# A change to a kernel

A Trainium2 kernel in raw Bass. Each change is traced through the code before it is run; then its result is given, and at the end why.

## The inputs

From the reference program:

~~~python
D_MODEL = 2048
BATCH = 1
SEQ = 256
DEPTH = 2
N_MIXERS = 2
N_ATTN_LAYERS = (DEPTH + 1) // 2
N_CONV_LAYERS = DEPTH // 2
HEAD_DIM = 128
N_HEADS = D_MODEL // HEAD_DIM
N_KV_HEADS = 4
N_REP = N_HEADS // N_KV_HEADS
IDX_HEADS = 16
IDX_DIM = 64
TOPK_MAX = 256
Q_BLOCK = 128
CONV_WIDTH = 3
FFN_HIDDEN = int(math.ceil(8 * D_MODEL / 3 / 256) * 256)
ROPE_THETA = 10000.0
RMS_EPS = 1e-6
Q_COLS = N_HEADS * HEAD_DIM
KV_COLS = N_KV_HEADS * HEAD_DIM
QI_COLS = IDX_HEADS * IDX_DIM
ATTN_IN_COLS = Q_COLS + 2 * KV_COLS + QI_COLS + IDX_DIM + IDX_HEADS
ATTN_SPLITS = (Q_COLS, Q_COLS + KV_COLS, Q_COLS + 2 * KV_COLS,
               Q_COLS + 2 * KV_COLS + QI_COLS, Q_COLS + 2 * KV_COLS + QI_COLS + IDX_DIM)
kernel_name = "hybrid_dsa_shortconv_swiglu"
_drawn_inputs = setup_inputs
def setup_inputs(seed: int = 0) -> dict:
    key = jax.random.key(seed)
    ks = jax.random.split(key, 16)
    f32 = jnp.float32
    def w(k, shape, fan_in):
        return jax.random.normal(k, shape, f32) * (fan_in ** -0.5)
    def gain(k, shape):
        return 1.0 + 0.02 * jax.random.normal(k, shape, f32)
    na, nc = N_ATTN_LAYERS, N_CONV_LAYERS
    return {
        "x": jax.random.normal(ks[0], (BATCH, SEQ, D_MODEL), f32),
        "attn_norm": gain(ks[1], (na, D_MODEL)),
        "attn_w_in": w(ks[2], (na, D_MODEL, ATTN_IN_COLS), D_MODEL),
        "attn_q_norm": gain(ks[3], (na, HEAD_DIM)),
        "attn_k_norm": gain(ks[4], (na, HEAD_DIM)),
        "attn_w_out": w(ks[5], (na, N_HEADS * HEAD_DIM, D_MODEL), N_HEADS * HEAD_DIM),
        "conv_norm": gain(ks[6], (nc, D_MODEL)),
        "conv_w_in": w(ks[7], (nc, D_MODEL, 3 * D_MODEL), D_MODEL),
        "conv_w": w(ks[8], (nc, CONV_WIDTH, D_MODEL), CONV_WIDTH),
        "conv_w_out": w(ks[9], (nc, D_MODEL, D_MODEL), D_MODEL),
        "ffn_norm": gain(ks[10], (DEPTH, D_MODEL)),
        "ffn_w_gate": w(ks[11], (DEPTH, D_MODEL, FFN_HIDDEN), D_MODEL),
        "ffn_w_up": w(ks[12], (DEPTH, D_MODEL, FFN_HIDDEN), D_MODEL),
        "ffn_w_down": w(ks[13], (DEPTH, FFN_HIDDEN, D_MODEL), FFN_HIDDEN),
    }
def setup_inputs(seed=0):
    import zlib
    import numpy as np
    out = dict(_drawn_inputs(seed))
    spreads = {}
    factors = {'attn_q_norm': 8.0, 'attn_k_norm': 8.0, 'conv_norm': 2.828, 'ffn_norm': 3.277}
    for name, (base, spread) in spreads.items():
        noise = np.random.default_rng([zlib.crc32(name.encode()), seed]).standard_normal(out[name].shape)
        drawn = base * np.exp(spread * noise) if base else spread * noise
        out[name] = jnp.asarray(drawn.astype(out[name].dtype))
    for name, factor in factors.items():
        out[name] = (out[name] * factor).astype(out[name].dtype)
    return out
~~~

## The kernel

This version passes the check below. Parts that the changes do not touch are left out, as marked.

~~~python
from contextlib import ExitStack
import numpy as np
import concourse.bass as bass
from concourse import mybir
from concourse.alu_op_type import AluOpType as ALU
ACT = mybir.ActivationFunctionType
F32 = mybir.dt.float32
F32R = mybir.dt.float32r
AX_X = mybir.AxisListType.X
P = 128
TOK = 256
D = 2048
KT = D // P
HEADS, KV, REP, HD = 16, 4, 4, 128
IH, ID = 16, 64
F = 5632
FT = F // P
# ... lines 18 to 20 left out
DEEP = 8
SLOT = 1024
WIDE, NARROW = 512, 256
# ... lines 24 to 30 left out
S_AO = S_QKV + KV * 12
S_GU0 = S_AO + 4 * 8
S_DN0 = S_GU0 + (FT // 4) * 16
S_CV = S_DN0 + 4 * 22
S_CO = S_CV + 4 * 24
S_GU1 = S_CO + 4 * 8
S_DN1 = S_GU1 + (FT // 4) * 16
S_END = S_DN1 + 4 * 22
BLOCKS = FT // 4
def stage_at(n):
    return n % RING if n < S_AO else (n - S_AO) % DEEP
def landed(n, loop_slots=0, i=0):
    if n < S_AO:
        return 16 * (n // RING + 1) + 16 * (loop_slots // RING) * i
    sooner = S_AO // RING if stage_at(n) < RING else 0
    return 16 * (sooner + (n - S_AO) // DEEP + 1) + 16 * (loop_slots // DEEP) * i
def trunk(nc, x, attn_w_in, attn_w_out, conv_w_in, conv_w_out, w_gate, w_up, w_down,
          gains, head_gains, conv_taps, tables, mats, bounds, out):
    with ExitStack() as ctx:
        def sb(name, shape, dt=F32, stack=ctx):
            return stack.enter_context(nc.sbuf_tensor(name, shape, dt))
        def sem(name):
            return ctx.enter_context(nc.semaphore(name))
        stage = sb("stage", [P, DEEP, SLOT])
        w_hi = sb("w_hi", [P, RING, SLOT], F32R)
        w_lo = sb("w_lo", [P, RING, SLOT], F32R)
        xs = sb("xs", [P, KT, 2 * TOK], F32R)
# ... lines 58 to 67 left out
        t_raw = sb("t_raw", [P, 3, WIDE], stack=raw_part)
# ... lines 69 to 76 left out
        t_hi = sb("t_hi", [P, 3, WIDE], F32R, stack=in_ffn)
        t_lo = sb("t_lo", [P, 3, WIDE], F32R, stack=in_ffn)
# ... lines 79 to 117 left out
        part.close()
        whole = ExitStack()
# ... lines 120 to 127 stand in the diff
        b_part = sb("b_part", [P, 4, TOK], stack=conv_part)
        ytap = sb("ytap", [P, 4, TOK], stack=conv_part)
# ... lines 130 to 135 left out
        act_rows, gate_rows, b_rows, junk_rows = (by_rows(buf) for buf in (total, gated, b_part, square))
        scaled = total
        mixed = gated[:, 0:2, :].rearrange("p a (b t) -> p (a b) t", b=2)
        whole_hidden = total[:, 0:2, :]
        mixed_hidden = total[:, 2:4, :].rearrange("p a (b t) -> p (a b) t", b=2)
        sh = xs[:, KT // 2:, :].rearrange("p k (b t) -> p (k b) t", b=2)
        def f32(ap):
            return ap.bitcast(F32)
        ps = ctx.enter_context(nc.psum_tensor("ps", [P, 8, 512], F32))
# ... lines 145 to 152 left out
        loaded = [sem(f"loaded{i}") for i in range(DEEP)]
# ... lines 154 to 160 left out
        xs_ready = sem("xs_ready")
        res_added = sem("res_added")
        x_scaled = sem("x_scaled")
# ... lines 164 to 171 stand in the diff
        whole_made = sem("whole_made")
        rows_in = sem("rows_in")
        hidden_step = sem("hidden_step")
# ... lines 175 to 177 left out
        evicted = sem("evicted")
# ... lines 179 to 246 left out
        conv_step = sem("conv_step")
        conv_mixed_hi = sem("conv_mixed_hi")
# ... lines 249 to 263 left out
        def bcast(ap, tiles):
            return ap.unsqueeze(1).to_broadcast([P, tiles, ap.shape[1]])
# ... lines 266 to 272 left out
        def merged(*steps):
            out = {}
            for part_steps in steps:
                for at, some in part_steps.items():
                    out[at] = out.get(at, []) + some
            return out
        X_BANKS = (2, 6)
        STREAM_BANKS = ((0, 2), (2, 4), (0, 2))
        QI_BANKS = ((0, 2), (2, 4))
# ... lines 282 to 291 stand in the diff
        TAIL_PAIRS = 3
        DOWN_SLOTS = (*((j // 2, j % 2) for j in range(FT - 2 * TAIL_PAIRS)),
                      *((kp, side) for side in range(2) for kp in range(FT // 2 - TAIL_PAIRS, FT // 2)))
        DOWN_EVICTS = 4
        CONV_FORMS = (4, 6, 2)
        FORM_SLOTS = (7, 13, 19, 25, 31)
        TAKE_SLOT = 41
        CONV_UNITS = 4
        LAYER_EVICTS = EVICTS * (BLOCKS + CONV_UNITS) + 2 * DOWN_EVICTS
        LAYER_UNITS = BLOCKS + 2 + CONV_UNITS
        CONV_PAIRS = ((4, 6), *((2, 4, 6),) * (CONV_UNITS - 1))
        CONV_MIXED = sum(map(len, CONV_PAIRS))
        FFN_MIXED, DN_MIXED = len(MIXED_PAIRS), len(DN_PAIRS)
        ALL_FFN_MIXED = (BLOCKS - 1) * FFN_MIXED + len(LAST_MIXED)
        LAYER_MIXED = ALL_FFN_MIXED + 2 * DN_MIXED + CONV_MIXED
        def mixed_of(i):
            return LAST_MIXED if isinstance(i, int) and i == BLOCKS - 1 else MIXED_PAIRS
# ... lines 309 to 316 left out
        def conv_mixed(i):
            return ALL_FFN_MIXED + 2 * DN_MIXED + sum(map(len, CONV_PAIRS[:i]))
        block = ctx.enter_context(nc.Block())
        @block.sync
        def _(sp):
            def load(n, pos, rows_of, width, depth=RING):
# ... lines 323 to 325 left out
                dst = stage[:, pos, 0:k * width].rearrange("p (k n) -> p k n", k=k)
# ... lines 327 to 346 left out
            with sp.Fori(0, KV) as g:
                n = S_QKV + 12 * g
                for s in range(4):
                    rows4 = slice(s * 4 * P, (s + 1) * 4 * P)
                    sp.wait_ge(lo_done, n + s - (RING - 1))
                    dst = stage[:, s, :].rearrange("p (k n) -> p k n", k=4)
                    for side, arrived in ((0, loaded[s]), (1, v_loaded[s])):
                        src = w_in[rows4, D + side * KV * HD:][:, bass.ds(HD * g, HD)]
# ... lines 355 to 403 left out
        def _(pe):
            def stream(n, banks, width, tiles, moving, ready=None, count=P, place=0, after=None,
                       only=None, every=1):
                per = SLOT // width if width >= NARROW else 4
                step = width if width >= NARROW else count
# ... lines 409 to 508 left out
            def score_heads(i):
# ... lines 510 to 513 left out
                for h in range(4):
                    half = slice(ID * (h % 2), ID * (h % 2) + ID)
# ... lines 516 to 609 left out
            last = KV - 1
# ... lines 611 to 619 left out
            def turn_hidden(blocks):
                pe.wait_ge(hid_made, 2 * blocks + 2)
                turn_rows(act_rows, FFN_TURN).then_inc(hid_turned, 1)
            def product(bank, x_of, b_hi, b_lo, start, stop):
                hi, lo = x_of
                pe.matmul(ps[:, bank, :], hi, b_hi, start=start, stop=False)
                pe.matmul(ps[:, bank, :], hi, b_lo, start=False, stop=False)
# ... lines 627 to 632 stand in the diff
                if form == 3:
                    return half(hs, 2 * kp, 1)
                return sh[:, 3 * s + form, 0:P], sh[:, 3 * s + form, P:TOK]
            def half_slot(slot, kk):
                cols = slice(kk * WIDE, (kk + 1) * WIDE)
                return w_hi[:, slot, cols], w_lo[:, slot, cols]
            def plain_slot(n, j, kp, side, pairs, operand, bank_free, p3_done=None):
# ... lines 640 to 650 left out
            def mixed_pair(n, kp, mixed_pairs, count, operand, mixed_operand, bank_free):
                s = mixed_pairs.index(kp)
                first, last = s == 0, s == len(mixed_pairs) - 1
                k1, k2 = 2 * kp, 2 * kp + 1
                g, u = 2 * kp % RING, (2 * kp + 1) % RING
                if first:
                    for bank in (P1, P5):
                        bank_free(bank)
                pe.wait_ge(lo_done, n + 2 * kp + 1)
                product(P1, half(operand, k1, 0), *half_slot(g, 0), first, last)
                product(P2, half(operand, k2, 0), *half_slot(g, 1), False, False).then_inc(slot_used, 1)
                pe.wait_ge(lo_done, n + 2 * kp + 2)
                product(P3, mixed_operand(kp, s, 2), *half_slot(u, 1), False, False)
                product(P5, mixed_operand(kp, s, 0), *half_slot(u, 0), first, last).then_inc(slot_used, 1)
# ... lines 665 to 673 stand in the diff
                    pe.wait_ge(p1_taken, LAYER_UNITS * layer + i + 1)
                else:
                    pe.wait_ge(evicted, ffn_evicts(layer, i) + EVICT_NO[bank])
            def evicted_of_down(layer, u, bank):
                if bank == P1:
                    pe.wait_ge(p1_taken, LAYER_UNITS * layer + BLOCKS + u + 1)
                elif bank in (P5, P6, P7):
                    pe.wait_ge(evicted, down_evicts(layer, u) + EVICT_NO[bank])
# ... lines 682 to 687 left out
            def ffn(layer, first, q):
                def free_at_first(bank):
                    if bank in (P2, P4):
                        pe.wait_ge(res_added, 4 * q - 1)
                    elif bank in (P1, P5):
                        pe.wait_ge(res_added, 4 * q)
                    elif bank in (P6, P7):
                        pe.wait_ge(x_scaled, 16 * layer + 16)
                def body(i, first_time):
                    n = first + 16 * i
                    def free_later(bank):
                        evicted_of_ffn(layer, i - 1, bank)
                        if bank in (P6, P7):
                            pe.wait_ge(hidden_ready, BLOCKS * layer + i)
                    bank_free = free_at_first if first_time else free_later
                    for kp in range(KT // 2):
                        if first_time and kp % 2 == 0:
                            pe.wait_ge(xs_ready, 4 * q + kp // 2 + 1)
                        if kp in mixed_of(i):
                            mixed_pair(n, kp, mixed_of(i), LAYER_MIXED * layer + FFN_MIXED * i, xs, x_mixed, bank_free)
                        else:
                            plain_slot(n, 2 * kp, kp, 0, KT // 2, xs, bank_free)
                            if kp == 1 and first_time:
                                turn_res(q, 3)
                            elif kp == 1:
                                turn_hidden(BLOCKS * layer + i - 1)
                            plain_slot(n, 2 * kp + 1, kp, 1, KT // 2, xs, bank_free)
                body(0, True)
                with pe.Fori(1, BLOCKS - 1) as i:
                    body(i, False)
                body(BLOCKS - 1, False)
            def down(layer, first):
                blocks = BLOCKS * (layer + 1)
                for u in range(2):
                    n = first + FT * u
                    def bank_free(bank):
                        if u:
                            evicted_of_down(layer, 0, bank)
                        else:
                            evicted_of_ffn(layer, BLOCKS - 1, bank)
                        if bank in (P6, P7):
                            if u == 0:
                                pe.wait_ge(hidden_ready, blocks)
                            elif layer == 0:
                                pe.wait_ge(xs_ready, 10)
                    if u == 0:
                        pe.wait_ge(hidden_ready, blocks - 1)
                    for j, (kp, side) in enumerate(DOWN_SLOTS):
                        if kp not in DN_PAIRS:
                            plain_slot(n, j, kp, side, FT // 2, hs, bank_free,
                                       half_made if u and layer and j == FT - 1 else None)
                        elif side == 0:
                            if u == 0:
                                pe.wait_ge(mixed_hidden_ready, DN_MIXED * layer + DN_PAIRS.index(kp) + 1)
                            mixed_pair(n, kp, DN_PAIRS, LAYER_MIXED * layer + ALL_FFN_MIXED + DN_MIXED * u, hs,
                                       hidden_mixed, bank_free)
                        if u == 0 and j == 2:
                            turn_hidden(blocks - 1)
                        if layer == 0 and u and j in (1, 3):
                            turn_res(2, j // 2)
# ... lines 748 to 756 left out
            for i in range(CONV_UNITS):
                n = S_CV + 24 * i
                def bank_free(bank):
                    if i == 0:
                        evicted_of_down(0, 1, bank)
                        if bank in (P6, P7):
                            pe.wait_ge(xs_ready, 12)
# ... lines 764 to 767 left out
                    else:
                        pe.wait_ge(evicted, conv_evicts(i - 1) + EVICT_NO[bank])
                for kp in range(KT // 2):
                    if i == 0 and kp % 2 == 0:
                        pe.wait_ge(xs_ready, 4 * 2 + kp // 2 + 1)
                    if kp in CONV_PAIRS[i]:
                        if i == 0:
# ... lines 775 to 781 stand in the diff
                    if kp < 2 and i == 0:
                        turn_res(2, 2 + kp)
                    elif kp == 0:
                        turn_b(i - 1)
                pe.wait_ge(evicted, conv_evicts(i) + EVICT_NO[P7])
                stream_rows(n + KT, (B_BANK, B_BANK + 1), KT, xs, after={2: [lambda: turn_z(i)]})
# ... lines 788 to 790 left out
            for j in range(4):
                if j == 0:
                    pe.wait_ge(evicted, conv_evicts(CONV_UNITS - 1) + EVICT_NO[P2])
# ... lines 794 to 799 left out
            ffn(1, S_GU1, 3)
            down(1, S_DN1)
        @block.scalar
        def _(act):
            def split(first, slots, per_loop=0, i=0, at=0, after_first=None):
# ... lines 805 to 811 stand in the diff
                        act.wait_ge(slot_used, n - (RING - 1))
                    nc.scalar.activation(w_hi[:, j % RING, :], stage[:, at, :], ACT.Copy).then_inc(hi_done, 1)
            def take_cross(banks, dst, n_done, sem_out, count=P):
                act.wait_ge(slot_used, n_done)
                b0, b1 = banks
                nc.scalar.activation(dst, ps[0:count, b0:b1, TOK:], ACT.Copy).then_inc(sem_out, 1)
# ... lines 818 to 821 left out
            def res_square(q, j):
                act.wait_ge(res_added, 4 * (q - 1) + (2 * (j // 2) + 2 if q == 2 else j + 1))
                act.wait_ge(res_squared, 4 + 8 * (q - 1) + 2 * j)
                for a in range(2):
                    nc.scalar.activation((act_rows if q == 2 else junk_rows)[:, a, :], res[:, a, WIDE * j:WIDE * (j + 1)], ACT.Square,
                                         accum_out=ss[:, q, a, j:j + 1]).then_inc(res_squared, 1)
            def res_high(q, j, bank=TURN_BANK):
                act.wait_ge(res_turned, 4 * q + j + 1)
                for m in range(4):
                    k = 4 * j + m
                    nc.scalar.activation(xs[:, k, 0:TOK], ps[:, bank + m // 2, TOK * (m % 2):TOK * (m % 2 + 1)],
                                         ACT.Copy, scale=gain[:, q, k:k + 1]).then_inc(res_hi, 1)
# ... lines 834 to 840 stand in the diff
                    nc.scalar.activation(scaled[:, m, :], ps[:, FFN_TURN + m // 2, TOK * (m % 2):TOK * (m % 2 + 1)],
# ... lines 842 to 850 stand in the diff
                                     scale=1.0 / D).then_inc(root_taken, 1)
            def steps_between(first, slots, steps, per_loop=0, i=0, at=0):
                for j in range(slots):
                    split(first, 1, per_loop, i, at + j)
                    for step in steps.get(j, ()):
                        step()
            act.dma_start(gain.ap(), gains).then_inc(in_gain, 16)
            act.wait_ge(in_gain, 16)
            for j in range(4):
                res_high(0, j, X_BANKS[j % 2])
                for n in (2 * j, 2 * j + 1):
                    act.wait_ge(loaded[n % RING], 16 * (n // RING + 1))
# ... lines 863 to 865 left out
                    nc.scalar.activation(w_hi[:, n % RING, 0:w], stage[:, n % RING, 0:w], ACT.Copy).then_inc(hi_done, 1)
# ... lines 867 to 947 left out
            def head_steps(p, at):
                steps = ([lambda: qkv_halves(p, 2)], [lambda: root_k(p), lambda: gain_q(p, 1), lambda: values(p)],
# ... lines 950 to 961 left out
            group(0, merged({0: [lambda: relu(1)], 3: [lambda: qi_halves(3)], 4: [lambda: relu(2)]},
                            kv_q01_steps(0), {7: [lambda: relu(3)]}))
            with act.Fori(1, KV) as g:
                group(g, merged(head_steps(g - 1, (1, 3, 5, 8, 11)), kv_q01_steps(g), {11: [lambda: out_high(g - 1)]}))
# ... lines 966 to 980 stand in the diff
                for a in range(2):
                    nc.scalar.activation(gate_rows[:, a, :], gate_rows[:, a, :], ACT.Silu,
                                         scale=rs[:, q, a:a + 1]).then_inc(silu_done, 1)
            def hidden_high(units, fb):
                act.wait_ge(hid_turned, units + 1)
                nc.scalar.activation(hs[:, bass.ds(4 * fb, 4), 0:TOK],
# ... lines 987 to 994 stand in the diff
                    split(first, 1, per_loop, i, j, None if s is None or j % 2 == 0 else count + s + 1)
                    if s is not None and j % 2:
                        if s == 0 and between is not None:
                            between()
                        mixed_high(count + s)
                    for step in steps.get(j, ()):
                        step()
            def ffn(layer, first, q):
                def unit_steps(i):
                    unit = LAYER_UNITS * layer + i
                    count = LAYER_MIXED * layer + FFN_MIXED * i
                    return {0: [lambda: take_p1(unit, first + 16 * i, mixed_of(i), count)], 2: [lambda: silu(layer, i, q)]}
                def unit(i, steps, between=None):
                    unit_slots(first, 16, mixed_of(i), LAYER_MIXED * layer + FFN_MIXED * i, steps, 16, i, between)
                def later_unit(i):
                    unit(i, unit_steps(i - 1), lambda: hidden_high(BLOCKS * layer + i - 1, i - 1))
                last = BLOCKS - 1
                unit(0, merged(norm_steps(q, 3), {10: [lambda: act.wait_ge(rs_ready, q)]}))
                with act.Fori(1, last) as i:
                    later_unit(i)
                later_unit(last)
                return merged(unit_steps(last), {6: [lambda: hidden_high(BLOCKS * layer + last, last)]})
# ... lines 1017 to 1023 left out
            def down(layer, first, before):
                def count(u):
                    return LAYER_MIXED * layer + ALL_FFN_MIXED + DN_MIXED * u
                def take(u):
                    return lambda: take_p1(LAYER_UNITS * layer + BLOCKS + u, first + FT * u, DN_PAIRS, count(u))
                forms = {at: [lambda s=s: hidden_forms_high(layer, s)] for s, at in enumerate(FORM_SLOTS)}
                unit_slots(first, FT, DN_PAIRS, count(0), merged(before, forms, {TAKE_SLOT: [take(0)]}))
                unit_slots(first + FT, FT, DN_PAIRS, count(1),
                           merged({TAKE_SLOT: [take(1)]}, {} if layer else two_norm_steps(0)))
                return merged(two_norm_steps(2), {9: [lambda: take_root(2)]})
# ... lines 1034 to 1037 left out
            def c_scale(i):
                act.wait_ge(evicted, conv_evicts(i) + EVICT_NO[P4])
                for a in range(2):
                    nc.scalar.activation(gate_rows[:, a, :], gate_rows[:, a, :], ACT.Copy,
                                         scale=rs[:, 2, a:a + 1]).then_inc(c_taken, 1)
# ... lines 1043 to 1049 stand in the diff
                    act.wait_ge(b_turned, i)
                for a in range(2):
                    nc.scalar.activation(b_rows[:, a, :], ps[:, B_BANK + a, :], ACT.Copy,
                                         scale=rs[:, 2, a:a + 1]).then_inc(b_taken, 1)
            def z_copy(i):
# ... lines 1055 to 1057 left out
                nc.scalar.activation(z[:, :, 2:TOK + 2],
                                     ps[:, TURN_BANK:TURN_BANK + 2, :].rearrange("p b (m t) -> p (b m) t", m=2),
                                     ACT.Copy).then_inc(z_copied, 1)
            def y_high(i):
                act.wait_ge(y_done, i + 1)
                nc.scalar.activation(hs[:, 4 * i:4 * i + 4, 0:TOK], y_full[:, :, :], ACT.Copy).then_inc(y_hi, 1)
            def b_steps(i):
                return {3: [lambda: b_take(i)], 6: [lambda: y_high(i)]}
            def conv(before):
                forms = {at: [lambda s=s: conv_forms_high(s, CONV_FORMS[s])] for s, at in enumerate((8, 10, 22))}
# ... lines 1068 to 1084 left out
        def _(dve):
# ... lines 1086 to 1107 left out
            def res_low(q, j, bank=TURN_BANK):
                for m in range(4):
                    k = 4 * j + m
                    dve.wait_ge(res_hi, 8 * q + 4 * j + 2 * (m // 2) + 2)
                    ins = nc.vector.scalar_tensor_tensor(
                        xs[:, k, TOK:], ps[:, bank + m // 2, TOK * (m % 2):TOK * (m % 2 + 1)], gain[:, q, k:k + 1],
                        f32(xs[:, k, 0:TOK]), ALU.mult, ALU.subtract)
                ins.then_inc(xs_ready, 1)
            def forms_low(q, j):
                dve.wait_ge(x_hi, 4 * (q // 2) + j + 1)
# ... lines 1118 to 1128 stand in the diff
                dve.wait_ge(mixed_step, step + 1)
# ... lines 1130 to 1140 stand in the diff
                dve.wait_ge(slot_used, n_done)
                b = ROW_BANKS[j % 2][0]
                now = res[:, :, WIDE * j:WIDE * (j + 1)]
                tt(now, now, ps[:, b:b + 2, :], ALU.add).then_inc(res_added, 1)
            def ss_sum(q):
                dve.wait_ge(res_squared, 4 + 8 * q)
                nc.vector.tensor_reduce(ssum[:, q, :], ss[:, q, :, :], AX_X, ALU.add).then_inc(ss_summed, 1)
            def rs_step(q):
                dve.wait_ge(root_taken, q)
# ... lines 1150 to 1157 stand in the diff
            def project(first, q, tiles, before):
                slots = tiles // 2
# ... lines 1160 to 1164 left out
            for j in range(4):
                res_low(0, j, X_BANKS[j % 2])
                for n in (2 * j, 2 * j + 1):
                    dve.wait_ge(hi_done, n + 1)
                    p, w = n % RING, START_WIDTHS[n % 2]
                    tt(w_lo[:, p, 0:w], stage[:, p, 0:w], f32(w_hi[:, p, 0:w]), ALU.subtract).then_inc(lo_done, 1)
            dve.wait_ge(in_small, 80)
            def ki_sum():
                dve.wait_ge(ki_cross, 1)
                tt(kiwi[0:80, :], ps[0:80, 4, 0:TOK], cross[0:80, 0, :], ALU.add).then_inc(qi_summed, 1)
# ... lines 1175 to 1297 left out
            def head_steps(p, at):
                steps = ([lambda: qkv_sum(p, 2)], [lambda: rope_k(p), lambda: sin_q(p, 0)],
# ... lines 1300 to 1314 left out
            steps_between(S_QKV + 12, 12, merged(
                kv_q01_steps(1), head_steps(0, (1, 3, 5, 6, 8, 11)),
                {2: [lambda: top_rounds((4, 5))], 4: [lambda: top_rounds((6,))],
                 5: [lambda: top_rounds((7,)), make_mask]}))
# ... lines 1319 to 1334 stand in the diff
            def take_up(at, n):
                dve.wait_ge(slot_used, n + KT)
                tt(act_rows, act_rows, ps[:, P3:P8 + 1, :], ALU.add).then_inc(evicted, 1)
                dve.wait_ge(evicted, at + 6)
            def hid(units, q):
                for a in range(2):
                    dve.wait_ge(silu_done, 2 * units + a + 1)
                    nc.vector.scalar_tensor_tensor(act_rows[:, a, :], act_rows[:, a, :], rs[:, q, a:a + 1],
                                                   gate_rows[:, a, :], ALU.mult, ALU.mult).then_inc(hid_made, 1)
            def hidden_low(units, fb):
                dve.wait_ge(hidden_hi, units + 1)
                tiles = bass.ds(4 * fb, 4)
# ... lines 1347 to 1368 stand in the diff
                    if s is not None and j % 2 == 0:
                        if s == 0 and ahead is not None:
                            ahead()
                        mix_weights(first, i, j, count + s)
# ... lines 1373 to 1379 left out
            def ffn(layer, first, q, before):
                done = BLOCKS * layer
                def unit_steps(i):
                    n = first + 16 * i
                    unit = LAYER_UNITS * layer + i
                    at = ffn_evicts(layer, i)
                    return {0: [lambda: take_mixed(unit, LAYER_MIXED * layer + FFN_MIXED * i + len(mixed_of(i)), at),
                                lambda: take_gate(n)],
                            1: [lambda: take_up(at, n)],
                            3: [lambda: hid(done + i, q)]}
                def unit(i, steps, ahead, between=None):
                    unit_slots(first, 16, mixed_of(i), LAYER_MIXED * layer + FFN_MIXED * i, steps, 16, i, ahead, between)
                def later_unit(i):
                    unit(i, unit_steps(i - 1), lambda: dve.wait_ge(hid_made, 2 * (done + i)),
                         lambda: hidden_low(done + i - 1, i - 1))
                last = BLOCKS - 1
                unit(0, before, lambda: dve.wait_ge(res_squared, 4 + 8 * q))
                with dve.Fori(1, last) as i:
                    later_unit(i)
                later_unit(last)
                return merged(unit_steps(last), {6: [lambda: hidden_low(done + last, last)]})
            def mix_hidden(layer, s):
                done = DN_MIXED * layer + s
                k1 = 2 * DN_PAIRS[s]
                dve.wait_ge(hid_turned, BLOCKS * (layer + 1))
                if done:
                    dve.wait_ge(mixed_hidden_ready, done)
                tt(whole_hidden, f32(hs[:, k1:k1 + 2, 0:TOK]), f32(hs[:, k1:k1 + 2, TOK:]), ALU.add).then_inc(whole_made, 1)
                dve.wait_ge(whole_made, done + 1)
                a11, a21 = (whole_hidden[:, 0, a * P:(a + 1) * P] for a in range(2))
                a12, a22 = (whole_hidden[:, 1, a * P:(a + 1) * P] for a in range(2))
                tt(mixed_hidden[:, 0, :], a21, a22, ALU.add).then_inc(hidden_step, 1)
                dve.wait_ge(hidden_step, 4 * done + 1)
# ... lines 1413 to 1419 stand in the diff
                tt(sh[:, 3 * s:3 * s + 3, P:TOK], mixed_hidden[:, 0:3, :], f32(sh[:, 3 * s:3 * s + 3, 0:P]), ALU.subtract)
                tt(hs[:, k1, TOK + P:], mixed_hidden[:, 3, :], f32(hs[:, k1, P:TOK]),
                   ALU.subtract).then_inc(mixed_hidden_ready, 1)
            def down(layer, first, before):
                done = LAYER_MIXED * layer + ALL_FFN_MIXED
# ... lines 1425 to 1431 left out
                def add_rows(u):
                    dve.wait_ge(evicted, down_evicts(layer, u) + DOWN_EVICTS)
                    for side, rows in enumerate((gate_rows, act_rows)):
                        tt(columns(u, side), columns(u, side), rows, ALU.add).then_inc(rows_in, 1)
# ... lines 1436 to 1446 left out
                forms = merged({at: [lambda s=s: mix_hidden(layer, s)] for s, at in enumerate(FORM_SLOTS)},
# ... lines 1448 to 1461 left out
            def z_mult(i):
                dve.wait_ge(c_taken, 2 * i + 2)
                for a in range(2):
                    nc.vector.scalar_tensor_tensor(act_rows[:, a, :], act_rows[:, a, :], rs[:, 2, a:a + 1],
                                                   gate_rows[:, a, :], ALU.mult, ALU.mult).then_inc(z_made, 1)
            def mix_conv(s, kp):
                k1 = 2 * kp
                dve.wait_ge(res_squared, 4 + 8 + 8)
                dve.wait_ge(xs_ready, 4 * 2 + kp // 2 + 1)
# ... lines 1471 to 1474 left out
                tt(whole_hidden, f32(xs[:, k1:k1 + 2, 0:TOK]), f32(xs[:, k1:k1 + 2, TOK:]), ALU.add).then_inc(conv_whole, 1)
                dve.wait_ge(conv_whole, s + 1)
                a11, a21 = (whole_hidden[:, 0, a * P:(a + 1) * P] for a in range(2))
                a12, a22 = (whole_hidden[:, 1, a * P:(a + 1) * P] for a in range(2))
                tt(mixed_hidden[:, 0, :], a21, a22, ALU.add).then_inc(conv_step, 1)
                dve.wait_ge(conv_step, 4 * s + 1)
# ... lines 1481 to 1490 stand in the diff
                if i == 0 and t == 0:
                    dve.wait_ge(zeros_set, 1)
                for m in range(4):
                    tap = taps[:, t, 4 * i + m:4 * i + m + 1]
                    src = z[:, m, t:t + TOK]
                    if t == 0:
                        ins = nc.vector.tensor_scalar(ytap[:, m, :], src, tap, None, ALU.mult)
                    else:
                        dve.wait_ge(tap_step, 12 * i + 4 * t + m - 3)
                        ins = nc.vector.scalar_tensor_tensor(ytap[:, m, :], src, tap, ytap[:, m, :],
                                                             ALU.mult, ALU.add)
                    ins.then_inc(tap_step, 1)
# ... lines 1503 to 1519 left out
            def conv(before):
                forms = merged({at: [lambda s=s: mix_conv(s, CONV_FORMS[s])] for s, at in enumerate((7, 9, 21))},
# ... lines 1522 to 1545 left out
        def _(pool):
# ... lines 1547 to 1549 left out
            def cos_products(g):
                pool.wait_ge(k_gained, g + 1)
                if not isinstance(g, int):
                    pool.wait_ge(s_made, 2 * g)
                nc.gpsimd.tensor_tensor(kr[:, :], k_gn[:, :], COS_H, ALU.mult).then_inc(k_cos, 1)
                pool.wait_ge(q_gained, 2 * g + 2)
                nc.gpsimd.tensor_tensor(qr[:, :, :], gated[:, :, :], bcast(COS_H, 4), ALU.mult).then_inc(q_cos, 1)
# ... lines 1557 to 1562 stand in the diff
    for at, dim in ((0, HD), (2, ID)):
        inv = np.float32(1.0) / np.float32(10000.0) ** (np.arange(0, dim, 2, dtype=np.float32) / np.float32(dim))
# ... lines 1565 to 1616 left out
~~~

## The check

Each version is built for the chip and then run in the instruction-level simulator with its race detector on. The run must end, and the outputs must be finite and agree with the reference within bounds. A version can fail by a data race, a semaphore race, a deadlock, NaN or inf, wrong values, a read of memory that it has not written, or a refusal by the build. The simulator fills memory that was never written with NaN and refuses most reads of bytes that still belong to an earlier tile.

## Change 1, to the kernel above

~~~diff
--- before.py
+++ after.py
@@ -120,8 +120,8 @@
         hs = sb("hs", [P, FT, 2 * TOK], F32R, stack=whole)
         whole.close()
         tail_part = ExitStack()
-        sb("hs_but_six_tiles", [P, FT - 6, 2 * TOK], F32R, stack=tail_part)
-        sx = sb("sx", [P, 3, 4, TOK], F32R, stack=tail_part)
+        sb("hs_but_last_blocks", [P, FT - 8, 2 * TOK], F32R, stack=tail_part)
+        sx = sb("sx", [P, 4, 4, TOK], F32R, stack=tail_part)
         tail_part.close()
         conv_part = ExitStack()
         sb("conv_outputs", [P, KT, 2 * TOK], F32R, stack=conv_part)
@@ -164,8 +164,9 @@
         x_hi = sem("x_hi")
         mixed_step = sem("mixed_step")
         mixed_hi = sem("mixed_hi")
+        mixed_read = sem("mixed_read")
         t_step = sem("t_step")
-        t_first = sem("t_first")
+        u1_added = sem("u1_added")
         t_high = sem("t_high")
         t_ready = sem("t_ready")
         t_used = sem("t_used")
@@ -282,10 +283,11 @@
         START_WIDTHS = (4 * (ID + IH), SLOT)
         ROW_BANKS = ((2, 3), (0, 1))
         P1, P2, P3, P4, P5, P6, P7, P8 = 0, 2, 4, 3, 1, 6, 7, 5
-        MIXED_PAIRS = (2, 4, 6)
-        LAST_MIXED = (2, 6)
-        FORM_PLACE = {4: 0, 2: 1, 6: 2}
-        MIXED_K = tuple(2 * kp for kp in MIXED_PAIRS)
+        MIXED_PAIRS = (2, 3, 5, 6)
+        LAST_MIXED = (2, 5)
+        FORM_PLACE = {3: 0, 6: 1, 2: 2, 5: 3}
+        CONV_PLACE = {4: 0, 2: 1, 6: 2}
+        MIXED_BY_CHUNK = tuple(tuple(kp for kp in MIXED_PAIRS if kp // 2 == j) for j in range(4))
         EVICTS = 6
         EVICT_NO = {P6: 1, P7: 2, P5: 4, P2: 5, P4: 5, P3: 6, P8: 6}
         DN_PAIRS = (6, 9, 12, 15, 18)
@@ -627,6 +629,8 @@
                 return pe.matmul(ps[:, bank, :], lo, b_hi, start=False, stop=stop)
             def half(operand, k, a):
                 return operand[:, k, a * P:(a + 1) * P], operand[:, k, TOK + a * P:TOK + (a + 1) * P]
+            def conv_x_mixed(kp, s, form):
+                return sx[:, CONV_PLACE[kp], form, 0:P], sx[:, CONV_PLACE[kp], form, P:TOK]
             def x_mixed(kp, s, form):
                 return sx[:, FORM_PLACE[kp], form, 0:P], sx[:, FORM_PLACE[kp], form, P:TOK]
             def hidden_mixed(kp, s, form):
@@ -665,9 +669,10 @@
                 if first:
                     bank_free(P6)
                     bank_free(P7)
-                pe.wait_ge(t_ready, count + s + 1)
-                product(P6, mixed_operand(kp, s, 1), t_hi[:, 1, :], t_lo[:, 1, :], first, last)
-                product(P4, half(operand, k2, 1), t_hi[:, 2, :], t_lo[:, 2, :], False, False)
+                pe.wait_ge(t_ready, 2 * (count + s) + 1)
+                product(P6, mixed_operand(kp, s, 1), t_hi[:, 2, :], t_lo[:, 2, :], first, last).then_inc(t_used, 1)
+                pe.wait_ge(t_ready, 2 * (count + s) + 2)
+                product(P4, half(operand, k2, 1), t_hi[:, 1, :], t_lo[:, 1, :], False, False)
                 product(P7, mixed_operand(kp, s, 3), t_hi[:, 0, :], t_lo[:, 0, :], first, last).then_inc(t_used, 1)
             def evicted_of_ffn(layer, i, bank):
                 if bank == P1:
@@ -775,7 +780,7 @@
                             pe.wait_ge(conv_mixed_ready, CONV_PAIRS[0].index(kp) + 1)
                         elif i == 1:
                             pe.wait_ge(conv_mixed_ready, 3)
-                        mixed_pair(n, kp, CONV_PAIRS[i], conv_mixed(i), xs, x_mixed, bank_free)
+                        mixed_pair(n, kp, CONV_PAIRS[i], conv_mixed(i), xs, conv_x_mixed, bank_free)
                         continue
                     for side in range(2):
                         plain_slot(n, 2 * kp + side, kp, side, KT // 2, xs, bank_free)
@@ -805,7 +810,7 @@
                 for j in range(at, at + slots):
                     n = first + per_loop * i + j
                     if after_first is not None:
-                        act.wait_ge(t_first, after_first)
+                        act.wait_ge(u1_added, 16 * after_first)
                     at = stage_at(first + j)
                     act.wait_ge(loaded[at], landed(first + j, per_loop, i))
                     if first + j >= RING:
@@ -834,7 +839,7 @@
             def forms_high(q, j):
                 done = 4 * (q // 2) + j
                 act.wait_ge(res_turned, 4 * q + j + 1)
-                act.wait_ge(mixed_step, 4 * (FFN_MIXED * (q // 2) + max(j - 1, 0)))
+                act.wait_ge(mixed_step, 4 * (FFN_MIXED * (q // 2) + sum(map(len, MIXED_BY_CHUNK[:j]))))
                 act.wait_ge(xs_ready, 4 * q + j)
                 for m in range(4):
                     k = 4 * j + m
@@ -842,9 +847,9 @@
                                          ACT.Copy, scale=gain[:, q, k:k + 1]).then_inc(x_scaled, 1)
                 act.wait_ge(x_scaled, 4 * done + 4)
                 nc.scalar.activation(xs[:, 4 * j:4 * j + 4, 0:TOK], scaled[:, :, :], ACT.Copy).then_inc(x_hi, 1)
-            def mixed_x_high(q, j):
-                act.wait_ge(mixed_step, 4 * (FFN_MIXED * (q // 2) + j))
-                nc.scalar.activation(sx[:, FORM_PLACE[MIXED_PAIRS[j - 1]], :, 0:P], mixed, ACT.Copy).then_inc(mixed_hi, 1)
+            def mixed_x_high(q, kp):
+                act.wait_ge(mixed_step, 4 * (FFN_MIXED * (q // 2) + MIXED_PAIRS.index(kp) + 1))
+                nc.scalar.activation(sx[:, FORM_PLACE[kp], :, 0:P], mixed, ACT.Copy).then_inc(mixed_hi, 1)
             def take_root(q):
                 act.wait_ge(ss_summed, q)
                 nc.scalar.activation(root[:, q, :], ssum[:, q, :], ACT.Sqrt, bias=eps[:, 0:1],
@@ -966,15 +971,15 @@
             last_head_steps = merged(head_steps(KV - 1, (1, 1, 2, 5, 7)), {7: [lambda: out_high(KV - 1)]})
             def norm_steps(q, j):
                 steps = {4: [lambda: res_square(q, j)], 6: [lambda: forms_high(q, j)]}
-                if j:
-                    steps = merged(steps, {7: [lambda: mixed_x_high(q, j)]})
+                forms = [lambda kp=kp: mixed_x_high(q, kp) for kp in MIXED_BY_CHUNK[j]]
+                steps = merged(steps, {8 if j == 3 else 7: forms})
                 return steps if j < 3 else merged(steps, {9: [lambda: take_root(q)]})
             def two_norm_steps(j):
                 return {4: [lambda: res_square(2, j)], 5: [lambda: res_high(2, j, FFN_TURN)],
                         6: [lambda: res_square(2, j + 1)], 7: [lambda: res_high(2, j + 1, FFN_TURN)]}
             def take_p1(unit, n, mixed_pairs, count):
                 act.wait_ge(slot_used, n + 2 * mixed_pairs[-1] + 1)
-                act.wait_ge(t_ready, count + len(mixed_pairs))
+                act.wait_ge(t_ready, 2 * (count + len(mixed_pairs)))
                 nc.scalar.activation(gate_rows[:, 0, :], ps[:, P1, :], ACT.Copy).then_inc(p1_taken, 1)
             def silu(layer, i, q):
                 act.wait_ge(evicted, ffn_evicts(layer, i) + EVICT_NO[P4])
@@ -987,8 +992,14 @@
                                      ps[:, FFN_TURN:FFN_TURN + 2, :].rearrange("p b (m t) -> p (b m) t", m=2),
                                      ACT.Copy).then_inc(hidden_hi, 1)
             def mixed_high(count):
-                act.wait_ge(t_step, 3 * count + 3)
-                nc.scalar.activation(t_hi[:, :, :], t_raw[:, :, :], ACT.Copy).then_inc(t_high, 1)
+                act.wait_ge(t_step, 2 * count + 1)
+                if not isinstance(count, int) or count:
+                    act.wait_ge(t_used, 2 * count - 1)
+                nc.scalar.activation(t_hi[:, 2, :], t_raw[:, 2, :], ACT.Copy).then_inc(t_high, 1)
+                act.wait_ge(t_step, 2 * count + 2)
+                if not isinstance(count, int) or count:
+                    act.wait_ge(t_used, 2 * count)
+                nc.scalar.activation(t_hi[:, 0:2, :], t_raw[:, 0:2, :], ACT.Copy).then_inc(t_high, 1)
             def unit_slots(first, slots, mixed_pairs, count, steps, per_loop=0, i=0, between=None):
                 for j in range(slots):
                     s = mixed_pairs.index(j // 2) if j // 2 in mixed_pairs else None
@@ -1043,7 +1054,7 @@
             def conv_forms_high(s, kp):
                 act.wait_ge(slot_used, S_CV)
                 act.wait_ge(conv_step, 4 * s + 4)
-                nc.scalar.activation(sx[:, FORM_PLACE[kp], :, 0:P], mixed_hidden, ACT.Copy).then_inc(conv_mixed_hi, 1)
+                nc.scalar.activation(sx[:, CONV_PLACE[kp], :, 0:P], mixed_hidden, ACT.Copy).then_inc(conv_mixed_hi, 1)
             def b_take(i):
                 act.wait_ge(slot_used, S_CV + 24 * i + 24)
                 if i:
@@ -1118,11 +1129,14 @@
                 ins = tt(xs[:, 4 * j:4 * j + 4, TOK:], scaled[:, :, :], f32(xs[:, 4 * j:4 * j + 4, 0:TOK]), ALU.subtract)
                 if j == 0:
                     ins.then_inc(xs_ready, 1)
-            def mix_x(q, j):
+            def mix_x(q, kp):
+                s, j = MIXED_PAIRS.index(kp), kp // 2
                 if j == 3:
-                    dve.wait_ge(t_ready, LAYER_MIXED * (q // 2) + 1)
-                m1 = MIXED_K[j - 1] % 4
-                step = 4 * (FFN_MIXED * (q // 2) + j - 1)
+                    dve.wait_ge(t_ready, 2 * (LAYER_MIXED * (q // 2) + 2))
+                elif kp != MIXED_BY_CHUNK[j][0]:
+                    dve.wait_ge(mixed_read, 2 * (q // 2) + 1)
+                m1 = 2 * kp % 4
+                step = 4 * (FFN_MIXED * (q // 2) + s)
                 a11, a21 = (scaled[:, m1, a * P:(a + 1) * P] for a in range(2))
                 a12, a22 = (scaled[:, m1 + 1, a * P:(a + 1) * P] for a in range(2))
                 tt(mixed[:, 0, :], a21, a22, ALU.add).then_inc(mixed_step, 1)
@@ -1130,11 +1144,13 @@
                 tt(mixed[:, 1, :], mixed[:, 0, :], a11, ALU.subtract).then_inc(mixed_step, 1)
                 dve.wait_ge(mixed_step, step + 2)
                 tt(mixed[:, 2, :], a12, mixed[:, 1, :], ALU.subtract).then_inc(mixed_step, 1)
-                tt(mixed[:, 3, :], a11, a21, ALU.subtract).then_inc(mixed_step, 1)
-            def mixed_x_low(q, j):
-                dve.wait_ge(mixed_hi, FFN_MIXED * (q // 2) + j)
-                at = FORM_PLACE[MIXED_PAIRS[j - 1]]
-                tt(sx[:, at, :, P:TOK], mixed, f32(sx[:, at, :, 0:P]), ALU.subtract).then_inc(xs_ready, 1)
+                tt(mixed[:, 3, :], a21, a11, ALU.subtract).then_inc(mixed_step, 1)
+            def mixed_x_low(q, kp):
+                s, j = MIXED_PAIRS.index(kp), kp // 2
+                dve.wait_ge(mixed_hi, FFN_MIXED * (q // 2) + s + 1)
+                at = FORM_PLACE[kp]
+                ins = tt(sx[:, at, :, P:TOK], mixed, f32(sx[:, at, :, 0:P]), ALU.subtract)
+                ins.then_inc(xs_ready if kp == MIXED_BY_CHUNK[j][-1] else mixed_read, 1)
                 if j == 3:
                     dve.wait_ge(xs_ready, 4 * q + 4)
             def res_add(q, j, n_done):
@@ -1150,8 +1166,10 @@
                 nc.vector.reciprocal(rs[:, q, :], root[:, q, :]).then_inc(rs_ready, 1)
             def norm_steps(q, j, n_done):
                 steps = {3: [lambda: res_add(q, j, n_done)], 6: [lambda: forms_low(q, j)]}
-                if j:
-                    steps = merged(steps, {6: [lambda: mix_x(q, j)], 7: [lambda: mixed_x_low(q, j)]})
+                for kp in MIXED_BY_CHUNK[j]:
+                    at = 7 if j == 3 or kp != MIXED_BY_CHUNK[j][0] else 6
+                    steps = merged(steps, {at: [lambda kp=kp: mix_x(q, kp)]},
+                                   {8 if j == 3 else 7: [lambda kp=kp: mixed_x_low(q, kp)]})
                 if j < 3:
                     return steps
                 return merged(steps, {8: [lambda: ss_sum(q)], 10: [lambda: rs_step(q)]})
@@ -1319,16 +1337,16 @@
             with dve.Fori(2, KV) as g:
                 steps_between(S_QKV, 12, merged(kv_q01_steps(g), head_steps(g - 1, (1, 3, 5, 6, 8, 11))), 12, g)
             last_head_steps = head_steps(KV - 1, (1, 1, 1, 5, 5, 7))
-            def add_in(dst, bank, src, count):
-                tt(dst, ps[:, bank, :], src, ALU.add).then_inc(evicted, 1)
+            def add_in(dst, bank, src, count, op=ALU.add):
+                tt(dst, ps[:, bank, :], src, op).then_inc(evicted, 1)
                 dve.wait_ge(evicted, count)
             def take_mixed(unit, count, at):
-                dve.wait_ge(t_used, count)
+                dve.wait_ge(t_used, 2 * count)
                 dve.wait_ge(p1_taken, unit + 1)
                 add_in(act_rows[:, 0, :], P6, gate_rows[:, 0, :], at + 1)
                 add_in(gate_rows[:, 1, :], P7, act_rows[:, 0, :], at + 2)
-                add_in(act_rows[:, 1, :], P5, gate_rows[:, 1, :], at + 3)
-                add_in(act_rows[:, 0, :], P5, act_rows[:, 0, :], at + 4)
+                add_in(act_rows[:, 1, :], P5, gate_rows[:, 1, :], at + 3, ALU.subtract)
+                add_in(act_rows[:, 0, :], P5, act_rows[:, 0, :], at + 4, ALU.subtract)
             def take_gate(n):
                 dve.wait_ge(slot_used, n + KT - 1)
                 tt(gate_rows, gate_rows, ps[:, P2:P4 + 1, :], ALU.add).then_inc(evicted, 1)
@@ -1347,22 +1365,20 @@
                 tt(hs[:, tiles, TOK:], ps[:, FFN_TURN:FFN_TURN + 2, :].rearrange("p b (m t) -> p (b m) t", m=2),
                    f32(hs[:, tiles, 0:TOK]), ALU.subtract).then_inc(hidden_ready, 1)
             def mix_weights(first, i, j, count):
-                for jj in (j, j + 1):
-                    dve.wait_ge(loaded[stage_at(first + jj)], landed(first + jj, 16, i))
+                dve.wait_ge(loaded[stage_at(first + j)], landed(first + j, 16, i))
+                dve.wait_ge(u1_added, 16 * (count + 1))
+                left = stage[:, stage_at(first + j), :].rearrange("p (k n) -> p k n", k=2)
+                u1, b22 = (stage[:, stage_at(first + j + 1), k * WIDE:(k + 1) * WIDE] for k in range(2))
                 if not isinstance(count, int) or count:
-                    dve.wait_ge(t_used, count)
-                b11, b21 = (stage[:, stage_at(first + j), k * WIDE:(k + 1) * WIDE] for k in range(2))
-                b12, b22 = (stage[:, stage_at(first + j + 1), k * WIDE:(k + 1) * WIDE] for k in range(2))
-                t3, t2, t4 = (t_raw[:, form, :] for form in range(3))
-                tt(t3, b22, b12, ALU.subtract).then_inc(t_step, 1)
-                tt(b12, b12, b11, ALU.subtract).then_inc(t_first, 1)
-                dve.wait_ge(t_first, count + 1)
-                tt(t2, b22, b12, ALU.subtract).then_inc(t_step, 1)
-                dve.wait_ge(t_step, 3 * count + 2)
-                tt(t4, b21, t2, ALU.subtract).then_inc(t_step, 1)
+                    dve.wait_ge(t_ready, 2 * count)
+                tt(t_raw[:, 2, :], u1, b22, ALU.subtract).then_inc(t_step, 1)
+                dve.wait_ge(t_step, 2 * count + 1)
+                tt(t_raw[:, 0:2, :], left, bcast(t_raw[:, 2, :], 2), ALU.subtract).then_inc(t_step, 1)
             def mixed_low(count):
-                dve.wait_ge(t_high, count + 1)
-                tt(t_lo[:, :, :], t_raw[:, :, :], f32(t_hi[:, :, :]), ALU.subtract).then_inc(t_ready, 1)
+                dve.wait_ge(t_high, 2 * count + 1)
+                tt(t_lo[:, 2, :], t_raw[:, 2, :], f32(t_hi[:, 2, :]), ALU.subtract).then_inc(t_ready, 1)
+                dve.wait_ge(t_high, 2 * count + 2)
+                tt(t_lo[:, 0:2, :], t_raw[:, 0:2, :], f32(t_hi[:, 0:2, :]), ALU.subtract).then_inc(t_ready, 1)
             def unit_slots(first, slots, mixed_pairs, count, steps, per_loop=0, i=0, ahead=None, between=None):
                 for j in range(slots):
                     s = mixed_pairs.index(j // 2) if j // 2 in mixed_pairs else None
@@ -1413,7 +1429,7 @@
                 tt(mixed_hidden[:, 1, :], mixed_hidden[:, 0, :], a11, ALU.subtract).then_inc(hidden_step, 1)
                 dve.wait_ge(hidden_step, 4 * done + 2)
                 tt(mixed_hidden[:, 2, :], a12, mixed_hidden[:, 1, :], ALU.subtract).then_inc(hidden_step, 1)
-                tt(mixed_hidden[:, 3, :], a11, a21, ALU.subtract).then_inc(hidden_step, 1)
+                tt(mixed_hidden[:, 3, :], a21, a11, ALU.subtract).then_inc(hidden_step, 1)
             def mixed_hidden_low(layer, s):
                 k1 = 2 * DN_PAIRS[s]
                 dve.wait_ge(mixed_hidden_hi, 2 * (DN_MIXED * layer + s) + 2)
@@ -1481,10 +1497,10 @@
                 tt(mixed_hidden[:, 1, :], mixed_hidden[:, 0, :], a11, ALU.subtract).then_inc(conv_step, 1)
                 dve.wait_ge(conv_step, 4 * s + 2)
                 tt(mixed_hidden[:, 2, :], a12, mixed_hidden[:, 1, :], ALU.subtract).then_inc(conv_step, 1)
-                tt(mixed_hidden[:, 3, :], a11, a21, ALU.subtract).then_inc(conv_step, 1)
+                tt(mixed_hidden[:, 3, :], a21, a11, ALU.subtract).then_inc(conv_step, 1)
             def conv_forms_low(s, kp):
                 dve.wait_ge(conv_mixed_hi, s + 1)
-                at = FORM_PLACE[kp]
+                at = CONV_PLACE[kp]
                 tt(sx[:, at, :, P:TOK], mixed_hidden, f32(sx[:, at, :, 0:P]), ALU.subtract).then_inc(conv_mixed_ready, 1)
             def conv_taps(i, t):
                 dve.wait_ge(z_copied, i + 1)
@@ -1557,6 +1573,32 @@
             cos_products(0)
             with pool.Fori(1, KV) as g:
                 cos_products(g)
+            def add_b11(n, j, loop_slots, i, b11):
+                at = stage_at(n + j)
+                pool.wait_ge(loaded[at], landed(n + j, loop_slots, i))
+                pool.dma_start(stage[:, at, 0:WIDE], b11, accum_op=ALU.add).then_inc(u1_added, 16)
+            def ffn(layer, first):
+                def unit(i):
+                    for kp in mixed_of(i):
+                        k1 = slice(2 * kp * P, (2 * kp + 1) * P)
+                        add_b11(first, 2 * kp + 1, 16, i, w_gate[layer][k1, :][:, bass.ds(WIDE * i, WIDE)])
+                unit(0)
+                with pool.Fori(1, BLOCKS - 1) as i:
+                    unit(i)
+                unit(BLOCKS - 1)
+            def down(layer, first):
+                for u in range(2):
+                    for kp in DN_PAIRS:
+                        k1 = slice(2 * kp * P, (2 * kp + 1) * P)
+                        add_b11(first + FT * u, 2 * kp + 1, 0, 0, w_down[layer][k1, 2 * WIDE * u:2 * WIDE * u + WIDE])
+            ffn(0, S_GU0)
+            down(0, S_DN0)
+            for i in range(CONV_UNITS):
+                for kp in CONV_PAIRS[i]:
+                    k1 = slice(2 * kp * P, (2 * kp + 1) * P)
+                    add_b11(S_CV + 24 * i, 2 * kp + 1, 0, 0, conv_w_in[k1, D + WIDE * i:D + WIDE * (i + 1)])
+            ffn(1, S_GU1)
+            down(1, S_DN1)
 def shape_constants():
     tables = np.zeros((P, 4, TOK), np.float32)
     pos = np.arange(TOK, dtype=np.float32)
~~~

### Trace

1. Hunks in order.
- `sx` grows from 3 to 4 places and its overlay on `hs` starts at tile 36 instead of 38.
- Semaphores `mixed_read` and `u1_added` are new; `t_first` goes.
- Pairs: `MIXED_PAIRS` (2,3,5,6), `LAST_MIXED` (2,5), new `FORM_PLACE`, `CONV_PLACE`, `MIXED_BY_CHUNK`.
- PE: `conv_x_mixed`; `mixed_pair` waits for `t_ready` in two halves and increments `t_used` twice; P6 reads form 2, P4 form 1, P7 form 0.
- ScalarE: `split` waits on `u1_added`; `forms_high`, `mixed_x_high`, `norm_steps`, `take_p1`, `mixed_high` and `conv_forms_high` are recounted.
- VectorE: `mix_x`, `mixed_x_low`, `norm_steps`, `add_in` with an op, `mix_weights` and `mixed_low` in two halves, form 3 negated in three places.
- GpSimd: accumulating DMAs add B11 onto the B12 half of the odd stage slot.

2. Algebra. u1 = b12+b11. Then t[2] = u1-b22, t[0] = b11-t[2] = b22-b12, and t[1] = b21-t[2]. With B12 and B22 negated, t[2] is Winograd's T2, u1 is -T1, t[0] is -T3' and t[1] is -T4'. Form 3 is now a21-a11, so P7 keeps S3*T3'. P5 holds -S1*T1'. The evictions compute P5-(P1+P6+P7) for row 1 and P5-(P1+P6) for row 0, which are C22 and C12 before P3. P3 still reads plain b22 and is added by `take_up`. The signs agree, also for side 0, where `gate_rows[:, 1]` = P1+P6+P7 takes P4 from `take_gate`.

3. B11 sources. For gate/up pair kp, rows are tile 2kp and columns `WIDE * i` of `w_gate`, with destination slot 2kp+1, columns 0:512. In down, `DN_PAIRS` ends at 18, below 38//2 = 19, so slots 2kp and 2kp+1 match `DOWN_SLOTS`. The conv column base D belongs to load lines left out. An accumulating DMA must be issued from GpSimd, and it is; both sides are fp32.

4. Does the accumulate race with the load or the split? GpSimd waits `loaded[at]` first. ScalarE waits `16 * after_first`, with `after_first = count + s + 1`. VectorE waits `16 * (count + 1)` before reading u1 and b22. The low split follows `hi_done`. Within one pair these lines order the bytes.

5. Is `u1_added` itself sound? Pairs 2 and 3 target slots 5 and 7, both inside the eight-deep stage. GpSimd may issue the second add once `loaded` of slot 7 is reached, with no wait for the first add. The Trainium skill's page on DMA says two in-flight DMAs sharing one semaphore can fill each other's count. A wait for 16 could therefore be met partly by the second DMA. This is a possible semaphore race; whether the detector counts increments of one queue as ordered is not shown.

6. The `t_*` counts. Pair c produces `t_step` 2c+1 and 2c+2, and likewise `t_high` and `t_ready`. For c=1: ScalarE overwrites `t_hi[:, 2]` after `t_used` 1, the P6 product of pair 0, and `t_hi[:, 0:2]` after `t_used` 2, its P7 product. VectorE overwrites `t_raw` after `t_ready` 2. `mixed_low` follows `t_high`, so `t_lo` inherits the protection. PE waits 2c+1 before P6 and 2c+2 before P4. `take_mixed` waits 2*count and `take_p1` 2*(count+len). These counts close.

7. The `sx` overlay. A place is 4*256*4 = 4096 bytes, two `hs` tiles of 2048. Places 0 and 1 are tiles 36 to 39, exactly block 9, written during block 10; places 2 and 3 are tiles 40 to 43, written afterwards. `LAST_MIXED` uses pairs 2 and 5, at places 2 and 3. `hidden_high` for block 9 waits `hid_turned`, whose transpose PE issues after block 9's products, so places 0 and 1 are no longer needed. What attention keeps at tiles 36 and 37 is in lines left out.

8. The x forms and `mixed_read`. `MIXED_BY_CHUNK` is: j=0 (), j=1 (2,3), j=2 (5,), j=3 (6,), since 5//2 is 2 and 6//2 is 3. On VectorE for j=1 the order is `mix_x(2)` at step 6, then `mixed_x_low(2)`, `mix_x(3)`, `mixed_x_low(3)` at step 7.
`ins.then_inc(xs_ready if kp == MIXED_BY_CHUNK[j][-1] else mixed_read, 1)` sends kp=2 to `mixed_read`, and kp=3, 5 and 6 to `xs_ready`. That is one `mixed_read` increment per layer.

9. What does the wait ask? `elif kp != MIXED_BY_CHUNK[j][0]: dve.wait_ge(mixed_read, 2 * (q // 2) + 1)` is reached only by kp=3.
- q=1 (`ffn` of layer 0; the PE call for layer 1 is `ffn(1, S_GU1, 3)`): the threshold is 1 and the value is 1 after `mixed_x_low(1, 2)`. It passes.
- q=3: before it the value is 1, and `mixed_x_low(3, 2)` makes it 2. The threshold is 2*1+1 = 3.
Can anything else raise it? The semaphore is created in this diff, so the unchanged left-out lines cannot name it, and the only printed increment is the one above. kp=5 and kp=6 both take the `xs_ready` branch. The value stops at 2.

10. Consequence. VectorE stands at `mix_x(3, 3)` for good. `mixed_x_low(3, 3)` never gives the chunk-1 increment of `xs_ready`, ScalarE's `mixed_x_high(3, 3)` waits on `mixed_step`, and PE's wait in `ffn(1, S_GU1, 3)` for `xs_ready` 4*3+2 = 14 at kp=2 can never be met. No increment depends on timing, so the stop occurs on every schedule. The call of `norm_steps(3, 1, ...)` is in left-out lines, but PE's wait for 14 requires that chunk.

11. The rest. `forms_high` waits 4*(4*(q//2)+n) with n = 0, 0, 2, 3 pairs of earlier chunks, matching four increments per pair. `mix_x` for j=3 waits for two weight pairs, which are slots 4 to 7; the order within step 7 is in left-out lines.

12. Ranking. The shared `u1_added` is a possible semaphore race already in layer 0, resting on how one queue's completions are judged. The `mixed_read` threshold of 3 against a total of 2 is certain. The forecast is a hang in the layer-1 norm before its FFN.

Verdict before the run: it deadlocks (chance of passing: 3 in 100).

### Result

The version failed with a semaphore race.

~~~text
SemaphoreRace: Activation (I-8973) waits for semaphore $133 u1_added >= 16, which can be met by Pool (I-14090) (incremented it to 16) and also by Pool (I-14092) (incremented it to 32): on hardware the wait may pass after either.
~~~

## Trying a fix

Step 5 found the named race: Activation (I-8973) waits for $133 `u1_added` >= 16, yet Pool (I-14092) can complete beside Pool (I-14090), so either may fill the count. Each add must be ordered behind its predecessor's full count. The threshold of 3 from step 9 is mended too.

~~~diff
--- before.py
+++ after.py
@@ -1135,5 +1135,5 @@
                     dve.wait_ge(t_ready, 2 * (LAYER_MIXED * (q // 2) + 2))
                 elif kp != MIXED_BY_CHUNK[j][0]:
-                    dve.wait_ge(mixed_read, 2 * (q // 2) + 1)
+                    dve.wait_ge(mixed_read, q // 2 + 1)
                 m1 = 2 * kp % 4
                 step = 4 * (FFN_MIXED * (q // 2) + s)
@@ -1574,13 +1574,16 @@
             with pool.Fori(1, KV) as g:
                 cos_products(g)
-            def add_b11(n, j, loop_slots, i, b11):
+            def add_b11(n, j, loop_slots, i, b11, count):
                 at = stage_at(n + j)
                 pool.wait_ge(loaded[at], landed(n + j, loop_slots, i))
+                if not isinstance(count, int) or count:
+                    pool.wait_ge(u1_added, 16 * count)
                 pool.dma_start(stage[:, at, 0:WIDE], b11, accum_op=ALU.add).then_inc(u1_added, 16)
             def ffn(layer, first):
                 def unit(i):
-                    for kp in mixed_of(i):
+                    for s, kp in enumerate(mixed_of(i)):
                         k1 = slice(2 * kp * P, (2 * kp + 1) * P)
-                        add_b11(first, 2 * kp + 1, 16, i, w_gate[layer][k1, :][:, bass.ds(WIDE * i, WIDE)])
+                        add_b11(first, 2 * kp + 1, 16, i, w_gate[layer][k1, :][:, bass.ds(WIDE * i, WIDE)],
+                                LAYER_MIXED * layer + FFN_MIXED * i + s)
                 unit(0)
                 with pool.Fori(1, BLOCKS - 1) as i:
@@ -1589,13 +1592,15 @@
             def down(layer, first):
                 for u in range(2):
-                    for kp in DN_PAIRS:
+                    for s, kp in enumerate(DN_PAIRS):
                         k1 = slice(2 * kp * P, (2 * kp + 1) * P)
-                        add_b11(first + FT * u, 2 * kp + 1, 0, 0, w_down[layer][k1, 2 * WIDE * u:2 * WIDE * u + WIDE])
+                        add_b11(first + FT * u, 2 * kp + 1, 0, 0, w_down[layer][k1, 2 * WIDE * u:2 * WIDE * u + WIDE],
+                                LAYER_MIXED * layer + ALL_FFN_MIXED + DN_MIXED * u + s)
             ffn(0, S_GU0)
             down(0, S_DN0)
             for i in range(CONV_UNITS):
-                for kp in CONV_PAIRS[i]:
+                for s, kp in enumerate(CONV_PAIRS[i]):
                     k1 = slice(2 * kp * P, (2 * kp + 1) * P)
-                    add_b11(S_CV + 24 * i, 2 * kp + 1, 0, 0, conv_w_in[k1, D + WIDE * i:D + WIDE * (i + 1)])
+                    add_b11(S_CV + 24 * i, 2 * kp + 1, 0, 0, conv_w_in[k1, D + WIDE * i:D + WIDE * (i + 1)],
+                            conv_mixed(i) + s)
             ffn(1, S_GU1)
             down(1, S_DN1)
~~~

With `pool.wait_ge(u1_added, 16 * count)` each later add is ordered after every increment that the consumers count, and the pair numbers match those on Activation and VectorE. `mixed_read` reaches 1 and 2 at q=1 and q=3, as now asked. The wait adds no cycle, since an issued add depends on nothing later. The remaining risks are the enlarged `sx` overlay against buffers in left-out lines, the order within step 7, and the printed signs. Chance of passing: 74 in 100.

The patched version passed the check.

The run confirms the two edits together; the patched version was not run on a chip. `pool.wait_ge(u1_added, 16 * count)` cures the race by ordering the adds themselves, in all three places that issue them. It gives up the overlap of one accumulating DMA with the next, and the rest of the change stays. No run tested the `mixed_read` hunk alone, so its need rests on the count in step 9.

## Why change 1 failed

The deciding rule is in the message, and the Trainium skill's DMA page agrees: with two DMAs in flight on one semaphore, the later one's engine completions can fill the earlier one's count. An increment that a wait does not count is safe when it is ordered after that wait or after the increments that the wait counted; here it was ordered after neither, since `add_b11` waited only for `loaded[at]`.

Before the change, B12 was combined in place by a VectorE instruction ending in `then_inc(t_first, 1)`. Those increments came from one engine in program order, with no DMA on that semaphore.

The repair's counts run through: FFN 0 to 41, down 42 to 51, convolution 52 to 62, layer 1 from 63.

By that page a chip could be harmed too: the split or `mix_weights` could read a slot whose add has partly landed. Not run.

The trace in hindsight. Step 5 cited the right rule, then left it at whether increments "of one queue" count as ordered. The same DMA page says that nothing orders DMAs across the 16 engines, and the printed `add_b11` held no wait on `u1_added`. That settled it before the run. Step 12 then ranked the race as only "possible" and forecast a hang. The order is missing on every schedule, and layer 0's first mixed unit is reached long before layer 1.

Step 4's conclusion that "within one pair these lines order the bytes" was false as well: its waits of ScalarE and VectorE are on the unsound count, so the wait for pair 0's add can pass before that add has fully landed.

Steps 8 to 10 stand by the code. That hang was not run, because the race stopped the check first. The patched version does not have it: `q // 2 + 1` asks for 1 and then 2, which one increment per layer supplies.

To carry over. When a change puts a stream of DMAs on one cumulative semaphore, check for each wait that every increment it does not count is ordered after that wait or after the increments that it counts. Issuing each DMA only after the previous one's full increment is one way to get this. A wait on a different semaphore helps only if it carries such an order, and the wait for the loads here did not. Where such a race lies in an earlier phase than a certain hang, forecast the race.
